# A change to a kernel

A Trainium2 kernel in raw Bass. Each change is traced through the code before it is run; then its result is given, and at the end why.

## The inputs

From the reference program:

~~~python
D_MODEL = 1024
BATCH = 1
SEQ = 256
DEPTH = 2
EPS = 1e-6
GLA_HEADS = 4
GLA_DK = 128
GLA_DV = 256
GLA_GATE_RANK = 16
GLA_GATE_TAU = 16.0
GLA_CHUNK = 64
GLA_PROJ = GLA_HEADS * (2 * GLA_DK + 2 * GLA_DV) + GLA_GATE_RANK
SWA_HEADS = 16
SWA_KV_HEADS = 4
SWA_GROUP = SWA_HEADS // SWA_KV_HEADS
SWA_HEAD_DIM = 64
SWA_WINDOW = 128
SWA_BLOCK = 128
ROT_DIM = SWA_HEAD_DIM // 4
ROPE_THETA = 500000.0
PEER_HEADS = 8
PEER_N_KEYS = 128
PEER_EXPERTS = PEER_N_KEYS * PEER_N_KEYS
PEER_TOPK = 16
PEER_QDIM = 256
PEER_BLOCK = 128
DEPTH_2 = 1
RET_HEADS = 4
RET_DK = 256
RET_DV = 256
RET_CHUNK = 128
MLA_HEADS = 8
MLA_NOPE = 128
MLA_ROPE = 64
MLA_V = 128
MLA_Q_LORA = 384
MLA_KV_LORA = 256
ATTN_BLOCK = 128
ROPE_THETA_2 = 10000.0
N_GROUPS = 4
EXPERTS_PER_GROUP = 8
TOP_K = 2
D_EXPERT = 256
RET_QK_W = RET_HEADS * RET_DK
RET_V_W = RET_HEADS * RET_DV
MLA_V_W = MLA_HEADS * MLA_V
IN_W = sum(SPLITS)
_drawn_inputs = setup_inputs
def setup_inputs(seed=0):
    out = dict(first_inputs(seed))
    for name, value in second_inputs(seed + 1).items():
        if name != "x":
            out[name + "_2"] = value
    return out
def setup_inputs(seed=0):
    import zlib
    import numpy as np
    out = dict(_drawn_inputs(seed))
    spreads = {}
    factors = {'norm_g': 3.077,
     'gla_b_g2': 3.75,
     'gla_norm_g': 5.56,
     'kv_mod_b': 4.792,
     'kv_norm_g': 8.0,
     'swa_sinks': 6.986,
     'norm1_2': 7.397,
     'norm2_2': 4.484,
     'q_norm_2': 8.0,
     'kv_norm_2': 8.0,
     'b_grp_2': 8.0,
     'b_exp_2': 6.089,
     'final_norm_2': 2.844}
    for name, (base, spread) in spreads.items():
        noise = np.random.default_rng([zlib.crc32(name.encode()), seed]).standard_normal(out[name].shape)
        drawn = base * np.exp(spread * noise) if base else spread * noise
        out[name] = __import__('jax').numpy.asarray(drawn.astype(out[name].dtype))
    for name, factor in factors.items():
        out[name] = (out[name] * factor).astype(out[name].dtype)
    return out
~~~

## The kernel

This version passes the check below. Parts that the changes do not touch are left out, as marked.

~~~python
from contextlib import ExitStack
import numpy as np
import concourse.bass as bass
from concourse import mybir
F32 = mybir.dt.float32
F32R = mybir.dt.float32r
I32 = mybir.dt.int32
U32 = mybir.dt.uint32
ALU = mybir.AluOpType
ACT = mybir.ActivationFunctionType
AX = mybir.AxisListType
P = 128
D = 1024
T = 256
DC = D // P
TT = T // P
# ... lines 17 to 21 left out
PH, NK, TOPK = 8, 128, 16
# ... lines 23 to 26 left out
NE = NG * EG
# ... lines 28 to 36 left out
CH = 1024
# ... lines 38 to 97 left out
def shape_constants():
# ... lines 99 to 103 left out
    c["iota"] = np.tile(r, (P, 1))
# ... lines 105 to 148 left out
def block_program(nc, stream, vecs, xin, pos, wg2, subk, consts, consts_g, consts_s, consts2, out):
    ctx = ExitStack()
    with ctx:
        def sb(name, shape, dt=F32):
            return ctx.enter_context(nc.sbuf_tensor(name, shape, dt))
# ... lines 154 to 176 left out
        ROUTE_TILE = 72
        arena = sb("arena", [P, ARENA])
        bank = [ctx.enter_context(nc.psum_tensor(f"bank{i}", [P, 512], F32)) for i in range(8)]
# ... lines 180 to 184 left out
        ident, ones, iota = C("ident"), C("ones"), C("iota")
# ... lines 186 to 198 left out
        def sem(name):
            if name not in sems:
                sems[name] = ctx.enter_context(nc.semaphore(name))
            return sems[name]
        counts = {}
        def signal(name):
            counts[name] = counts.get(name, 0) + 1
            return sem(name)
        def signalled(name):
            return counts[name]
# ... lines 209 to 224 left out
        def open_tile(name):
            n = tile_no[name] = len(tile_no)
            return bank[n % 4]
        def tile_of(name):
            return bank[tile_no[name] % 4]
        def full_sem(name):
            return full[tile_no[name] % 4]
        def filled(name):
            return tile_no[name] // 4 + 1
        def free_sem(name):
            return free[tile_no[name] % 4]
        def freed(name):
            return tile_no[name] // 4 + 2
        class Bag:
            pass
        G, R, A, S, M, E, B, G2 = (Bag() for _ in range(8))
# ... lines 241 to 262 left out
        R.subk = ph(2 * NK).rearrange("p (f n) -> p f n", f=2)
        R.q = ph(16 * T).rearrange("p (j t) -> p j t", j=16)
        R.s = ph(TT * 16 * NK).rearrange("p (a g n) -> p a g n", a=2, g=16)
        R.s2 = ph(16 * NK).rearrange("p (g n) -> p g n", g=16)
        R.v = ph(TT * 256).rearrange("p (a g k) -> p a g k", a=2, g=16)
        R.ix = ph(TT * 256).rearrange("p (a g k) -> p a g k", a=2, g=16)
        R.ixf = ph(TT * 256).rearrange("p (a g k) -> p a g k", a=2, g=16)
        R.cand = R.q[:, 0:8, :]
        R.cand2 = R.q[:, 8:16, :]
        R.cs = ph(128).rearrange("p (h k) -> p h k", h=PH)
        R.ci = ph(128).rearrange("p (h k) -> p h k", h=PH)
        R.ca = ph(128)
        R.cb = ph(128)
        R.caf = ph(128)
        R.cbf = ph(128)
        R.sum = ph(16)
        R.pick = ph(TT * 3 * 128).rearrange("p (a k n) -> p a k n", a=2, k=3)
# ... lines 280 to 289 left out
        S.k = ph(4 * T).rearrange("p (c t) -> p c t", c=4)
        S.v = ph(TT * 512).rearrange("p (a n) -> p a n", a=2)
        S.q = ph(8 * T).rearrange("p (c t) -> p c t", c=8)
        S.tmp = ph(T)
        S.cst = ph(NCS)
        S.h = ph(8 * T).rearrange("p (c t) -> p c t", c=8)
        S.mask, S.perm = S.cst[:, 0:384], S.cst[:, 384:384 + P]
# ... lines 297 to 637 left out
        def gla_pe(pe):
# ... lines 639 to 667 left out
            for n in range(NCH):
# ... lines 669 to 683 left out
                for h in range(GH if n < NCH - 1 else 0):
                    if n == 0:
                        pe.wait_ge(free_sem(f"g_kt{h}"), freed(f"g_kt{h}"))
                    ps = slice((n % 2) * GC, (n % 2 + 1) * GC)
                    t = open_tile(f"g_u{n}{h}")
# ... lines 689 to 691 left out
            for h in range(GH):
                pe.wait_ge(sem("g_sq"), h + 1)
                t = open_tile(f"g_ss{h}")
# ... lines 695 to 701 left out
        def peer_pe(pe, l):
# ... lines 703 to 708 left out
            for a in range(TT):
                for h in range(PH):
# ... lines 711 to 713 left out
                    t = open_tile(f"{n}_s{a}{h}")
                    pe.wait_ge(free_sem(f"{n}_s{a}{h}"), freed(f"{n}_s{a}{h}") - 1)
                    for half in range(2):
                        mm = pe.matmul(t[:, half * NK:(half + 1) * NK], R.q[:, 2 * h + half, a * P:(a + 1) * P],
                                       R.subk[:, half, :], start=True, stop=True)
                    mm.then_inc(full_sem(f"{n}_s{a}{h}"), 1)
            if l == 0:
# ... lines 721 to 736 stand in the diff
            pe.sem_inc(sem(f"{n}_parts_free"), HALVES)
            with pe.Fori(0, T // TURN) as it:
                for k in range(GROUPS):
                    pe.wait_ge(sem(f"{n}_table_free"), it * GROUPS + (k + 1))
# ... lines 741 to 745 left out
                    for s in range(4 * k, 4 * k + 4):
                        mm = pe.matmul(bank[4 + k][:, (s % 4) * P:(s % 4 + 1) * P], hot2[:, s, :].bitcast(F32),
# ... lines 748 to 752 left out
            pe.wait_ge(sem(f"{n}_gelu"), NK)
# ... lines 754 to 756 left out
        def up_pe(pe, l, first, last):
            n = f"p{l}"
            with pe.Fori(first // 4, last // 4) as it:
                for k in range(4):
                    for j in range(2):
# ... lines 762 to 764 left out
                        for q in range(4):
                            ws = slice(q * P, (q + 1) * P)
                            for i, (wp, hp) in enumerate(((0, 0), (0, 1), (1, 0))):
                                mm = pe.matmul(bank[k][:, 0:T], w[:, wp, ws], h_parts[:, hp, 4 * j + q, :],
# ... lines 769 to 773 left out
        def down_pe(pe, l):
            n = f"p{l}"
            for b in range(4, 8):
                pe.matmul(bank[b][:, 0:384], C("cols")[0:1, 5:6].broadcast_to([1, P]), cst[0:1, 0:384],
                          start=True, stop=False, skip_group_check=True)
                pe.matmul(bank[b][:, 384:512], C("cols")[0:1, 5:6].broadcast_to([1, P]), cst[0:1, 0:P],
                          start=False, stop=False, skip_group_check=True)
            with pe.Fori(0, NK // 16) as it:
                for k in range(16):
# ... lines 783 to 793 left out
                    if k % 4 == 3:
                        m = k // 4
                        pe.wait_ge(sem("mod_made"), it * 4 + (mod_number(MODS_DOWN[l][0]) + m + 1))
                        column(pe, bank[0][:, bass.ds(it * 4 + m, 1)], mod_parts(MODS_DOWN[l])[m]).then_inc(sem("mod_column"), 1)
            column(pe, bank[0][:, 511:512], ones).then_inc(sem(f"{n}_sum"), 1)
# ... lines 799 to 1092 left out
        def root_act(act, u, r):
# ... lines 1094 to 1097 left out
            else:
                act.wait_ge(sem("square_sum"), NORMS.index(u) + 1)
                act.activation(r, bank[7][:, 0:T], ACT.Ln, scale=1.0 / D, bias=eps_col).then_inc(signal("norm_ln"), 1)
# ... lines 1101 to 1107 left out
        def copy_act(act, dst, name, src=None, func=ACT.Copy):
            act.wait_ge(full_sem(name), filled(name))
# ... lines 1110 to 1123 left out
        def gla_act(act):
# ... lines 1125 to 1141 left out
            for h in range(GH):
                act.wait_ge(sem("g_o"), h + 1)
                if h >= 2:
                    act.wait_ge(full_sem(f"g_ss{h - 2}"), filled(f"g_ss{h - 2}"))
                act.activation(G.sq[:, h % 2, :, :], bank[4 + h][:, :].rearrange("p (e t) -> p e t", e=2),
# ... lines 1147 to 1149 left out
        def peer_act(act, l):
            n = f"p{l}"
            evict_split(act, evictions(act, f"peer{l}_q", f"{n}_q", lambda j: R.q[:, j, :], 16))
            for a in range(TT):
                for h in range(PH):
# ... lines 1155 to 1165 left out
            def gelu(i, k, count):
                act.wait_ge(sem(f"{n}_half_free"), HALVES + count)
                act.activation(W[:, i, :], bank[k][:, 0:T], ACT.Gelu).then_inc(sem(f"{n}_gelu"), 1)
            def tile_at(i):
                return 16 * ((base + i) // RING + 1)
            for i in range(3):
# ... lines 1172 to 1179 stand in the diff
                        high((k + 3) % 8, it * 16 + 2 * (k + 3), it * 32 + tile_at(k + 3), base)
            for i in range(NK - 8, NK):
                gelu(slice(i, i + 1), i % 4, 2 * (i + 1))
                if i + 3 < NK:
                    high((i + 3) % 8, 2 * (i + 3), tile_at(i + 3), base)
            act.wait_ge(sem(f"{n}_negated"), 1)
            for it in range(T // TURN):
                for i, k in enumerate(SCALED_G):
# ... lines 1188 to 1191 left out
                    for s in range(4 * k, 4 * k + 4):
                        tok = slice(it * TURN + s, it * TURN + s + 1)
# ... lines 1194 to 1216 left out
        def back_act(act, n):
            act.wait_ge(sem(f"{n}_sum"), 1)
            for a in range(4):
                act.activation(B.y[:, a, :], bank[4 + a][:, :], ACT.Copy).then_inc(signal(f"{n}_ysb"), 1)
# ... lines 1221 to 1234 left out
        def attention_copies_act(act, n, heads, outp):
            def out(h):
                act.wait_ge(full_sem(f"{n}_o{h}"), filled(f"{n}_o{h}"))
                outp(h, tile_of(f"{n}_o{h}")).then_inc(free_sem(f"{n}_o{h}"), 1)
                act.wait_ge(free_sem(f"{n}_o{h}"), freed(f"{n}_o{h}"))
            for h in range(heads):
                if h >= 2:
                    act.wait_ge(full_sem(f"{n}_o{h - 2}"), filled(f"{n}_o{h - 2}"))
# ... lines 1243 to 1258 left out
        def mix_act(act):
# ... lines 1260 to 1285 left out
            act.wait_ge(full_sem("r_s3"), filled("r_s3"))
# ... lines 1287 to 1309 left out
        def moe_act(act):
# ... lines 1311 to 1319 left out
            def silu(par, up_halves):
                act.wait_ge(sem("e_half_free"), up_halves)
                act.activation(E.sa[:, par, :], bank[2 * par][:, :], ACT.Silu).then_inc(sem("e_silu"), 1)
# ... lines 1323 to 1394 left out
        def mean_dve(dve, i, total, width, done, count):
            dve.tensor_scalar(mean[:, i, :], total, 1.0 / width, EPS, ALU.mult, ALU.add).then_inc(done, 1)
            dve.wait_ge(done, count)
        def root_dve(dve, u, r, t, n=1, out=None, m=None):
# ... lines 1399 to 1401 left out
            dve.tensor_tensor(t, r, r, ALU.mult).then_inc(signal("dve_step"), 1)
            dve.wait_ge(sem("dve_step"), signalled("dve_step"))
            dve.scalar_tensor_tensor(t, t, -0.5, m, ALU.mult, ALU.mult).then_inc(signal("dve_step"), 1)
            dve.wait_ge(sem("dve_step"), signalled("dve_step"))
            dve.scalar_tensor_tensor(r if out is None else out, t, 1.5, r, ALU.add, ALU.mult).then_inc(signal("dve_step"), 1)
            dve.wait_ge(sem("dve_step"), signalled("dve_step"))
        def inv_root_dve(dve, u, r, t, tiles, width):
            for i, tile in enumerate(tiles):
                dve.wait_ge(full_sem(tile), filled(tile))
                mean_dve(dve, i, tile_of(tile)[:, 0:T], width, free_sem(tile), freed(tile))
# ... lines 1412 to 1422 left out
        def norm_mid_dve(dve):
            norm_root_dve(dve, "mid")
            r1, r2 = rs[:, :], M.r[:, 0, :]
            dve.tensor_tensor(M.r[:, 1, :], r1, r1, ALU.mult).then_inc(signal("dve_step"), 1)
            dve.wait_ge(sem("dve_step"), signalled("dve_step"))
            dve.tensor_tensor(M.r[:, 1, :], bank[6][:, 0:T], M.r[:, 1, :], ALU.mult).then_inc(signal("dve_step"), 1)
            dve.wait_ge(sem("dve_step"), signalled("dve_step"))
# ... lines 1430 to 1435 left out
                dve.wait_ge(sem("dve_step"), signalled("dve_step"))
# ... lines 1437 to 1443 left out
                dve.tensor_copy(h_parts[:, 0, cs, :], src[:, cs, :]).then_inc(signal("dve_step"), 1)
                dve.wait_ge(sem("dve_step"), signalled("dve_step"))
# ... lines 1446 to 1453 left out
        def update_dve(dve, tile, gate, chunks=range(DC)):
            for c in chunks:
                dve.wait_ge(full_sem(f"{tile}{c}"), filled(f"{tile}{c}"))
                t = tile_of(f"{tile}{c}")
                dve.scalar_tensor_tensor(xT[:, c, :], t[:, 0:T], gate[:, c:c + 1], xT[:, c, :],
                                                      ALU.mult, ALU.add).then_inc(free_sem(f"{tile}{c}"), 1)
                dve.wait_ge(free_sem(f"{tile}{c}"), freed(f"{tile}{c}"))
        def wrap(dve, r, tmp):
            for op, lim, step in ((ALU.is_gt, PI_IN, -TWO_PI), (ALU.is_lt, -PI_IN, TWO_PI)):
                dve.tensor_scalar(tmp, r, lim, step, op, ALU.mult).then_inc(signal("dve_step"), 1)
                dve.wait_ge(sem("dve_step"), signalled("dve_step"))
                dve.tensor_tensor(r, r, tmp, ALU.add).then_inc(signal("dve_step"), 1)
                dve.wait_ge(sem("dve_step"), signalled("dve_step"))
            dve.tensor_scalar(r, r, PI_IN, -PI_IN, ALU.min, ALU.max).then_inc(signal("dve_step"), 1)
            dve.wait_ge(sem("dve_step"), signalled("dve_step"))
# ... lines 1469 to 1473 left out
        def first_mods_dve(dve, which):
            c_b = cact[:, 0:8].unsqueeze(2).broadcast_to([P, DC, P])
            for i in which:
# ... lines 1477 to 1482 left out
                for w in (512, 256):
                    dve.tensor_tensor(buf[:, 0:w], buf[:, 0:w], buf[:, w:2 * w], ALU.add).then_inc(signal("dve_step"), 1)
                    dve.wait_ge(sem("dve_step"), signalled("dve_step"))
                dve.tensor_tensor(first_part(i), buf[:, 0:P], buf[:, P:2 * P], ALU.add).then_inc(sem("first_made"), 1)
        def mod_dve(dve):
            dve.wait_ge(full_sem("mod"), filled("mod"))
            t = tile_of("mod")
            dve.tensor_tensor(modv[:, 0:FIRST_MODS], t[:, 0:FIRST_MODS], V("mod_b")[:, 0:FIRST_MODS], ALU.add).then_inc(free_sem("mod"), 1)
            dve.wait_ge(free_sem("mod"), freed("mod"))
            gains_dve(dve, ((0, "ng0a", 8),))
        def mods_dve(dve, g):
            dve.wait_ge(full_sem(f"mods{g}"), filled(f"mods{g}"))
            at = slice(8 * g, 8 * g + 8)
            dve.tensor_tensor(modv[:, at], tile_of(f"mods{g}")[:, 0:8], V("mod_b")[:, at], ALU.add).then_inc(free_sem(f"mods{g}"), 1)
            dve.wait_ge(free_sem(f"mods{g}"), freed(f"mods{g}"))
        def rope_dve(dve):
# ... lines 1499 to 1501 left out
            dve.tensor_copy(ang, posi).then_inc(signal("dve_step"), 1)
            dve.wait_ge(sem("dve_step"), signalled("dve_step"))
            dve.tensor_scalar(ang, ang, inv, None, ALU.mult).then_inc(signal("dve_step"), 1)
            dve.wait_ge(sem("dve_step"), signalled("dve_step"))
            dve.tensor_scalar(k.bitcast(I32), ang, 1.0 / TWO_PI, None, ALU.mult).then_inc(signal("dve_step"), 1)
            dve.wait_ge(sem("dve_step"), signalled("dve_step"))
            dve.tensor_copy(kf, k.bitcast(I32)).then_inc(signal("dve_step"), 1)
            dve.wait_ge(sem("dve_step"), signalled("dve_step"))
            for c in (C1, C2, C3):
                dve.scalar_tensor_tensor(ang, kf, -c, ang, ALU.mult, ALU.add).then_inc(signal("dve_step"), 1)
                dve.wait_ge(sem("dve_step"), signalled("dve_step"))
            wrap(dve, ang, kf)
            dve.tensor_scalar(rope_s[:, :], ang, 1.0, None, ALU.mult).then_inc(signal("dve_step"), 1)
            dve.wait_ge(sem("dve_step"), signalled("dve_step"))
            dve.tensor_scalar(rope_c[:, :], ang, TWO_PI / 4, None, ALU.add).then_inc(signal("dve_step"), 1)
            dve.wait_ge(sem("dve_step"), signalled("dve_step"))
# ... lines 1518 to 1520 left out
            dve.tensor_scalar(rope_s[:, :], rope_s[:, :], sign, None, ALU.mult).then_inc(signal("dve_step"), 1)
            dve.wait_ge(sem("dve_step"), signalled("dve_step"))
        def gains_dve(dve, which):
            for i, g, at in which:
                dve.scalar_tensor_tensor(gain[:, i, :], modv[:, at:at + 8], 1.0, V(g), ALU.add, ALU.mult).then_inc(signal("dve_step"), 1)
            dve.wait_ge(sem("dve_step"), signalled("dve_step"))
        def exp_dve(dve, dst, x, tmp, tmp2):
            k = tmp.bitcast(I32)
            dve.tensor_scalar(k, x, 1.0 / LN2, None, ALU.mult).then_inc(signal("dve_step"), 1)
            dve.wait_ge(sem("dve_step"), signalled("dve_step"))
            dve.tensor_copy(tmp2, k).then_inc(signal("dve_step"), 1)
            dve.wait_ge(sem("dve_step"), signalled("dve_step"))
            dve.scalar_tensor_tensor(x, tmp2, -LN2_HI, x, ALU.mult, ALU.add).then_inc(signal("dve_step"), 1)
            dve.wait_ge(sem("dve_step"), signalled("dve_step"))
            dve.scalar_tensor_tensor(x, tmp2, -LN2_LO, x, ALU.mult, ALU.add).then_inc(signal("dve_step"), 1)
            dve.wait_ge(sem("dve_step"), signalled("dve_step"))
            dve.tensor_scalar(k, tmp2, 127.0, None, ALU.add).then_inc(signal("dve_step"), 1)
            dve.wait_ge(sem("dve_step"), signalled("dve_step"))
            dve.tensor_scalar(k, k, 23, None, ALU.logical_shift_left).then_inc(signal("dve_step"), 1)
            dve.wait_ge(sem("dve_step"), signalled("dve_step"))
# ... lines 1541 to 1543 left out
            dve.tensor_scalar(dst, x, c[8], None, ALU.mult).then_inc(signal("dve_step"), 1)
            dve.wait_ge(sem("dve_step"), signalled("dve_step"))
            for i in range(7, 0, -1):
                dve.scalar_tensor_tensor(dst, dst, c[i], x, ALU.add, ALU.mult).then_inc(signal("dve_step"), 1)
                dve.wait_ge(sem("dve_step"), signalled("dve_step"))
            dve.scalar_tensor_tensor(dst, dst, 1.0, tmp, ALU.add, ALU.mult).then_inc(signal("dve_step"), 1)
            dve.wait_ge(sem("dve_step"), signalled("dve_step"))
        def gla_dve(dve):
            for h in range(GH):
                dve.wait_ge(full_sem(f"g_z{h}"), filled(f"g_z{h}"))
                t = tile_of(f"g_z{h}")
                dve.tensor_scalar(G.z[:, h, :], t[:, 0:T], V("gla_b")[:, h:h + 1], None, ALU.add).then_inc(free_sem(f"g_z{h}"), 1)
# ... lines 1556 to 1559 left out
            dve.scalar_tensor_tensor(G.z, G.z, 0.0, G.e, ALU.min, ALU.add).then_inc(signal("dve_step"), 1)
            dve.wait_ge(sem("dve_step"), signalled("dve_step"))
            for h in range(GH):
                dve.tensor_tensor_scan(G.b[:, h, :], G.cst[:, P:P + T], G.z[:, h, :], 0.0, ALU.mult, ALU.add).then_inc(signal("dve_step"), 1)
                dve.wait_ge(sem("dve_step"), signalled("dve_step"))
            dve.tensor_scalar(G.b, G.b, 1.0 / TAU, -87.0, ALU.mult, ALU.max).then_inc(signal("dve_step"), 1)
            dve.wait_ge(sem("dve_step"), signalled("dve_step"))
            exp_dve(dve, G.z, G.b, G.e, G.e2)
            dve.reciprocal(G.e, G.z).then_inc(signal("dve_step"), 1)
            dve.wait_ge(sem("dve_step"), signalled("dve_step"))
# ... lines 1570 to 1575 left out
            dve.tensor_copy(G.dec.rearrange("p h n -> p (h n)"), z4[:, :, GC - 1]).then_inc(signal("dve_step"), 1)
            dve.wait_ge(sem("dve_step"), signalled("dve_step"))
            dve.tensor_tensor(kd4, k4, z4[:, :, GC - 1:GC].broadcast_to([P, GH * NCH, GC]), ALU.mult).then_inc(signal("g_kd"), 1)
# ... lines 1579 to 1582 left out
            for h in range(GH):
                dve.wait_ge(full_sem(f"g_s{h}"), filled(f"g_s{h}"))
                t = tile_of(f"g_s{h}")
                dve.tensor_tensor(G.sm[:, h, :].rearrange("p (b t) -> p b t", b=2),
                                               t[:, 0:T].rearrange("p (b t) -> p b t", b=2),
                                               G.cst[:, 0:P].unsqueeze(1).broadcast_to([P, 2, P]), ALU.mult).then_inc(free_sem(f"g_s{h}"), 1)
# ... lines 1589 to 1595 left out
            for n in range(NCH - 1):
                for h in range(GH):
                    dve.wait_ge(full_sem(f"g_u{n}{h}"), filled(f"g_u{n}{h}"))
                    t = tile_of(f"g_u{n}{h}")
# ... lines 1600 to 1602 left out
                    else:
                        ins = dve.scalar_tensor_tensor(new, G.st[:, h, n % 2, :], G.dec[:, h, n:n + 1], t[:, 0:GDV],
                                                       ALU.mult, ALU.add)
# ... lines 1606 to 1608 left out
            dve.wait_ge(sem("dve_step"), signalled("dve_step"))
            for h in range(GH):
                dve.wait_ge(sem("g_sq"), h + 1)
                ins = dve.tensor_tensor(G.o[:, 2 * h:2 * h + 2, :], bank[4 + h][:, :].rearrange("p (e t) -> p e t", e=2),
# ... lines 1613 to 1615 left out
            for h in range(GH):
                dve.tensor_tensor(G.o[:, 2 * h:2 * h + 2, :], G.o[:, 2 * h:2 * h + 2, :],
                                  G.r[:, h:h + 1, :].broadcast_to([P, 2, T]), ALU.mult).then_inc(signal("g_y"), 1)
            for g in (3, 4):
                mods_dve(dve, g)
            gains_dve(dve, ((1, "ng0b", 32),))
# ... lines 1622 to 1634 stand in the diff
                    if g % 2 == 0:
                        dve.wait_ge(free_sem(f"{n}_s{a}{g // 2}"), freed(f"{n}_s{a}{g // 2}"))
                    ins = dve.max(v[:, g, 0:8], R.s[:, a, g, :])
                ins.then_inc(signal("dve_step"), 1)
                dve.wait_ge(sem("dve_step"), signalled("dve_step"))
# ... lines 1640 to 1643 left out
                dve.wait_ge(sem("dve_step"), signalled("dve_step"))
# ... lines 1645 to 1647 left out
                dve.wait_ge(sem("dve_step"), signalled("dve_step"))
# ... lines 1649 to 1651 left out
                dve.wait_ge(sem("dve_step"), signalled("dve_step"))
                dve.tensor_copy(ixf, ix).then_inc(signal("dve_step"), 1)
                dve.wait_ge(sem("dve_step"), signalled("dve_step"))
                if a == 0:
                    dve.wait_ge(free_sem(f"{n}_s{TT - 1}{PH - 1}"), freed(f"{n}_s{TT - 1}{PH - 1}"))
# ... lines 1657 to 1664 stand in the diff
                    ins = dve.max(R.cs[:, h, 0:8], R.cand[:, h, :])
                ins.then_inc(signal("dve_step"), 1)
                dve.wait_ge(sem("dve_step"), signalled("dve_step"))
                for h in range(PH):
                    dve.max_index(ci[:, h, 0:8], R.cs[:, h, 0:8], R.cand[:, h, :])
                    ins = dve.match_replace(R.cand2[:, h, :], R.cs[:, h, 0:8], R.cand[:, h, :], LOW)
                ins.then_inc(signal("dve_step"), 1)
                dve.wait_ge(sem("dve_step"), signalled("dve_step"))
                for h in range(PH):
                    ins = dve.max(R.cs[:, h, 8:16], R.cand2[:, h, :])
                ins.then_inc(signal("dve_step"), 1)
                dve.wait_ge(sem("dve_step"), signalled("dve_step"))
                for h in range(PH):
                    ins = dve.max_index(ci[:, h, 8:16], R.cs[:, h, 8:16], R.cand2[:, h, :])
# ... lines 1679 to 1682 left out
                dve.tensor_tensor(R.cs, R.cs, R.sum[:, 0:8].unsqueeze(2).broadcast_to([P, PH, TOPK]),
                                            ALU.subtract).then_inc(signal("dve_step"), 1)
                dve.wait_ge(sem("dve_step"), signalled("dve_step"))
                weights = R.pick[:, a, 2, :]
# ... lines 1687 to 1692 left out
                dve.wait_ge(sem("dve_step"), signalled("dve_step"))
                dve.tensor_scalar(R.cb.bitcast(U32), cif, 15, None, ALU.bitwise_and).then_inc(signal("dve_step"), 1)
                dve.wait_ge(sem("dve_step"), signalled("dve_step"))
                dve.tensor_copy(R.caf, R.ca.bitcast(U32)).then_inc(signal("dve_step"), 1)
# ... lines 1697 to 1713 stand in the diff
                dve.reciprocal(R.sum[:, 8:16], R.sum[:, 0:8]).then_inc(signal("dve_step"), 1)
                dve.wait_ge(sem("dve_step"), signalled("dve_step"))
                dve.tensor_tensor(w3, w3,
# ... lines 1717 to 1727 stand in the diff
                dve.wait_ge(sem(f"{n}_hot_free"), it * GROUPS + (GROUPS + k + 1))
                part = W[:, :, bass.ds(it * TURN + 4 * k, 4)]
                dve.tensor_tensor(part, part, bank[4 + k][:, :].rearrange("p (t i) -> p i t", t=4),
                                  ALU.mult).then_inc(sem(f"{n}_table_free"), 1)
            iota_p, gates_p = bank[0][:, 0:P], bank[0][:, P:P + T]
            dve.tensor_copy(iota_p, iota)
            dve.tensor_copy(gates_p, route[:, 2, :]).then_inc(signal("dve_step"), 1)
            dve.wait_ge(sem("dve_step"), signalled("dve_step"))
            def ones2(it, k):
                dve.wait_ge(sem(f"{n}_hot_free"), it * GROUPS + (k + 1))
                dve.tensor_tensor(hot2[:, 4 * k:4 * k + 4, :], iota_p.unsqueeze(1).broadcast_to([P, 4, P]),
                                  route[:, 1, bass.ds(it * TURN + 4 * k, 4)].unsqueeze(2).broadcast_to([P, 4, P]),
                                  ALU.is_equal).then_inc(sem(f"{n}_hot2"), 1)
            def picked(it):
# ... lines 1742 to 1744 left out
                dve.scalar_tensor_tensor(part, part, 0.0, gates_p[:, bass.ds(it * TURN + 4 * k, 4)].unsqueeze(2)
                                         .broadcast_to([P, 4, P]), ALU.is_equal, ALU.mult).then_inc(sem(f"{n}_picked_hot"), 1)
# ... lines 1747 to 1775 left out
            dve.tensor_tensor(modv[:, lo:hi], bank[0][:, 0:hi - lo], V("mod_b")[:, lo:hi], ALU.add).then_inc(sem(f"{n}_mods"), 1)
# ... lines 1777 to 1779 left out
        def softmax_dve(dve, n, heads, scale, mask, sinks):
            for g in range(heads // HG):
                gs = slice(g * HG, (g + 1) * HG)
                for h in range(g * HG, (g + 1) * HG):
                    dve.wait_ge(full_sem(f"{n}_s{h}"), filled(f"{n}_s{h}"))
# ... lines 1785 to 1789 left out
                dve.tensor_reduce(A.m[:, 1, gs], A.p[:, gs, P:3 * P], AX.X, ALU.max).then_inc(signal("dve_step"), 1)
# ... lines 1791 to 1800 left out
            for g in range(heads // HG):
                gs = slice(g * HG, (g + 1) * HG)
                dve.wait_ge(sem(f"{n}_exp"), (g + 1) * HG)
                if sinks is not None:
                    dve.wait_ge(sem("w_sink"), g + 1)
                    dve.tensor_tensor(A.l[:, :, gs], A.l[:, :, gs], A.m[:, :, gs], ALU.add).then_inc(signal("dve_step"), 1)
# ... lines 1807 to 1813 left out
        def rotate_dve(dve, x, tile, cos, sin, tmp, name):
            dve.wait_ge(full_sem(tile), filled(tile))
# ... lines 1816 to 1820 left out
            dve.tensor_tensor(x, x, tmp, ALU.add).then_inc(signal(name), 1)
            dve.wait_ge(sem(name), signalled(name))
        def swa_dve(dve):
# ... lines 1824 to 1833 left out
            for a in range(TT):
                dve.wait_ge(full_sem(f"kv_v0{a}"), filled(f"kv_v0{a}"))
# ... lines 1836 to 1854 left out
        def mix_dve(dve):
# ... lines 1856 to 1876 left out
            def latent_means():
                for i, (u, width) in enumerate((("cq", QL), ("ckv", KVL))):
                    tile = f"n{u}_ss"
                    dve.wait_ge(full_sem(tile), filled(tile))
                    mean_dve(dve, i, tile_of(tile)[:, 0:T], width, free_sem(tile), freed(tile))
# ... lines 1882 to 1909 left out
            for h in range(RH):
                dve.wait_ge(full_sem(f"r_s{h}"), filled(f"r_s{h}"))
# ... lines 1912 to 1915 left out
            for h in range(RH):
                dve.wait_ge(full_sem(f"r_mean{h}"), filled(f"r_mean{h}"))
                t = tile_of(f"r_mean{h}")
                y = M.y[:, 2 * h:2 * h + 2, :]
                dve.scalar_tensor_tensor(y, t[:, 0:T].unsqueeze(1).broadcast_to([P, 2, T]), -1.0 / 256, y,
                                                      ALU.mult, ALU.add).then_inc(free_sem(f"r_mean{h}"), 1)
# ... lines 1922 to 1938 left out
            def scale_out(cs):
                for c in cs:
                    dve.wait_ge(full_sem(f"r_o{c}"), filled(f"r_o{c}"))
# ... lines 1942 to 1947 left out
            for c in range(DC):
                dve.wait_ge(full_sem(f"m_out{c}"), filled(f"m_out{c}"))
# ... lines 1950 to 1952 left out
                dve.tensor_tensor(M.mg[:, c, :], M.gr[:, c, :], M.gm[:, c, :], ALU.add).then_inc(sem("merged"), 1)
            update_dve(dve, "mix", mod(112 + 16))
        def moe_dve(dve):
# ... lines 1956 to 1958 left out
            for a in range(TT):
                dve.wait_ge(full_sem(f"e_l{a}"), filled(f"e_l{a}"))
                t = tile_of(f"e_l{a}")
                dve.tensor_tensor(E.l[:, a, :], t[:, 0:NG + NE], V("rb"), ALU.add).then_inc(free_sem(f"e_l{a}"), 1)
# ... lines 1963 to 1982 left out
            dve.tensor_tensor(E.oh, bc(E.if8[:, :, 0:1], NG), iota_b(NG), ALU.is_equal).then_inc(signal("dve_step"), 1)
# ... lines 1984 to 1988 left out
            dve.tensor_tensor(t4, l4, E.oh.unsqueeze(3).broadcast_to([P, TT, NG, EG]), ALU.mult).then_inc(signal("dve_step"), 1)
            dve.wait_ge(sem("dve_step"), signalled("dve_step"))
            dve.tensor_reduce(E.g8, E.tmp.rearrange("p a (g e) -> p a e g", g=NG), AX.X, ALU.add).then_inc(signal("dve_step"), 1)
# ... lines 1992 to 1996 left out
            dve.tensor_reduce(E.w[:, :, 1:2], E.x8[:, :, 0:NG], AX.X, ALU.add).then_inc(signal("dve_step"), 1)
            dve.wait_ge(sem("dve_step"), signalled("dve_step"))
            dve.wait_ge(sem("e_vexp"), 1)
            dve.scalar_tensor_tensor(E.w[:, :, 4:5], E.w[:, :, 0:1], 1.0, E.w[:, :, 1:2], ALU.add, ALU.mult).then_inc(signal("dve_step"), 1)
# ... lines 2001 to 2005 left out
            for k, dst in ((0, E.ew), (1, E.ew2)):
                dve.tensor_tensor(dst, bc(E.if8[:, :, k:k + 1], EG), iota_b(EG), ALU.is_equal).then_inc(signal("dve_step"), 1)
# ... lines 2008 to 2010 left out
            dve.tensor_tensor(E.ew, E.ew, E.ew2, ALU.add).then_inc(signal("dve_step"), 1)
            dve.wait_ge(sem("dve_step"), signalled("dve_step"))
            dve.tensor_tensor(E.gate.rearrange("p a (g e) -> p a g e", g=NG),
                                        E.oh.unsqueeze(3).broadcast_to([P, TT, NG, EG]),
                                        E.ew.unsqueeze(2).broadcast_to([P, TT, NG, EG]), ALU.mult).then_inc(signal("e_gate"), 1)
# ... lines 2016 to 2033 left out
            def add_up(e, k, expert, step, summed):
                dve.wait_ge(sem("e_half_free"), step(2 * k + e + HALVES - 1))
                dve.wait_ge(sem("e_summed"), summed + 2 * (e + 1))
                for a in range(TT):
                    n = 2 * a + e
                    dve.scalar_tensor_tensor(B.y[:, n, :], bank[4 + n][:, :], E.gate[:, a, expert], B.y[:, n, :],
                                             ALU.mult, ALU.add).then_inc(sem("e_summed"), 1)
# ... lines 2041 to 2060 left out
            for e in (30, 31):
                expert(6 * e - 2, (e - 1) % 2, e, same, slice(e - 2, e - 1), 4 * (e - 2))
            hidden(1, NE)
            lows((6 * NE - 2, 6 * NE - 1), same)
            last = slice(NE - 2, NE - 1)
# ... lines 2066 to 2068 left out
            for e in range(2):
                add_up(e, 6 * NE, slice(NE - 1, NE), same, 4 * (NE - 1))
            mods_dve(dve, 19)
            update_dve(dve, "e_y", mod(112 + 40))
        def peer_pool(pool, l):
            n, base = f"p{l}", MO[f"peer{l}_u"][0]
            with pool.Fori(0, NK // 4) as it:
                for k in range(4):
                    for j in range(2):
                        half = 2 * k + j
                        pool.wait_ge(sem(f"{n}_high"), it * 8 + (half + 1))
# ... lines 2080 to 2087 stand in the diff
                    pool.tensor_tensor(hot1[:, 4 * k:4 * k + 4, :], iota.unsqueeze(1).broadcast_to([P, 4, P]),
                                       route[:, 0, bass.ds(it * TURN + 4 * k, 4)].unsqueeze(2).broadcast_to([P, 4, P]),
                                       ALU.subtract).then_inc(sem(f"{n}_diff"), 1)
            pool.wait_ge(sem(f"{n}_hot_free"), GROUPS + T // 4)
            seg = MODS_DOWN[l]
            first, j0 = (0, 2)[l], mod_number(seg[0])
            c_b = cact[:, 0:8].unsqueeze(2).broadcast_to([P, DC, P])
            c2_b = cact[:, 8:16].unsqueeze(2).broadcast_to([P, DC, P])
# ... lines 2096 to 2111 left out
        def mod_pool(pool, seg, i, j, c_b, it=None):
# ... lines 2113 to 2118 left out
            pool.tensor_tensor(buf[:, 0:512], buf[:, 0:512], buf[:, 512:1024], ALU.add).then_inc(sem("mod_step"), 1)
            pool.wait_ge(sem("mod_step"), step(2))
            pool.tensor_tensor(buf[:, 0:256], buf[:, 0:256], buf[:, 256:512], ALU.add).then_inc(sem("mod_step"), 1)
# ... lines 2122 to 2127 left out
            pool.tensor_tensor(part, buf[:, 0:P], buf[:, P:2 * P], ALU.add).then_inc(sem("mod_made"), 1)
# ... lines 2129 to 2179 left out
def layout(x):
# ... lines 2181 to 2221 left out
    w3 = x["w3_2"][0].reshape(NE, DC, P, 2, P).transpose(0, 3, 2, 1, 4).reshape(NE, 2, P, CH)
# ... lines 2223 to 2261 left out
~~~

## The check

Each version is built for the chip and then run in the instruction-level simulator with its race detector on. The run must end, and the outputs must be finite and agree with the reference within bounds. A version can fail by a data race, a semaphore race, a deadlock, NaN or inf, wrong values, a read of memory that it has not written, or a refusal by the build. The simulator fills memory that was never written with NaN and refuses most reads of bytes that still belong to an earlier tile.

## Change 1, to the kernel above

~~~diff
--- before.py
+++ after.py
@@ -721,16 +721,11 @@
                 pe.wait_ge(free_sem("mods6"), freed("mods6"))
             pe.sem_inc(sem(f"{n}_half_free"), HALVES)
             up_pe(pe, l, 0, ROUTE_TILE)
-            pe.wait_ge(sem(f"{n}_gelu"), ROUTE_TILE)
             for a in range(TT):
                 pe.wait_ge(sem(f"{n}_picked"), a + 1)
-                t = open_tile(f"{n}_rt{a}")
-                pe.wait_ge(free_sem(f"{n}_rt{a}"), freed(f"{n}_rt{a}") - 1)
                 for k in range(3):
-                    mm = pe.transpose(t[:, k * P:(k + 1) * P], R.pick[:, a, k, :], ident)
-                mm.then_inc(full_sem(f"{n}_rt{a}"), 1)
-            for a in range(TT):
-                pe.wait_ge(free_sem(f"{n}_rt{a}"), freed(f"{n}_rt{a}"))
+                    mm = pe.transpose(bank[4 + a][:, k * P:(k + 1) * P], R.pick[:, a, k, :], ident)
+                mm.then_inc(sem(f"{n}_turned"), 1)
             up_pe(pe, l, ROUTE_TILE, NK)
             pe.sem_inc(sem(f"{n}_hot_free"), GROUPS)
             pe.sem_inc(sem(f"{n}_table_free"), GROUPS)
@@ -1172,8 +1167,7 @@
                 high(i, 2 * i, tile_at(i), base)
             for first, last in ((0, ROUTE_TILE), (ROUTE_TILE, NK - 8)):
                 if first:
-                    for a in range(TT):
-                        act.wait_ge(free_sem(f"{n}_rt{a}"), freed(f"{n}_rt{a}"))
+                    act.wait_ge(sem(f"{n}_picked"), TT)
                 with act.Fori(first // 8, last // 8) as it:
                     for k in range(8):
                         gelu(bass.ds(it * 8 + k, 1), k % 4, it * 16 + 2 * (k + 1))
@@ -1622,13 +1616,16 @@
             update_dve(dve, "g_out", mod(16))
         def peer_dve(dve, l):
             n = f"p{l}"
-            iota16 = iota[:, 0:TOPK]
+            iota16 = bank[7][:, 0:TOPK]
+            values_p = bank[7][:, TOPK:TOPK + 256].rearrange("p (g k) -> p g k", g=16)
             parts_dve(dve, n, f"{l}b")
             for j in range(2, 16):
                 split_lows(dve, f"peer{l}_q", j)
             if l == 0:
                 for g in (5, 6):
                     mods_dve(dve, g)
+            dve.tensor_copy(iota16, iota[:, 0:TOPK]).then_inc(signal("dve_step"), 1)
+            dve.wait_ge(sem("dve_step"), signalled("dve_step"))
             for a in range(TT):
                 v, ix, ixf = R.v[:, a], R.ix[:, a].bitcast(U32), R.ixf[:, a]
                 for g in range(16):
@@ -1657,8 +1654,11 @@
                 v4 = v.rearrange("p (h f) k -> p h f k", f=2)
                 i4 = ixf.rearrange("p (h f) k -> p h f k", f=2)
                 c4 = R.cand.rearrange("p h (x y) -> p h x y", x=TOPK)
+                p4 = values_p.rearrange("p (h f) k -> p h f k", f=2)
+                dve.tensor_copy(values_p, v).then_inc(signal("dve_step"), 1)
+                dve.wait_ge(sem("dve_step"), signalled("dve_step"))
                 dve.tensor_tensor(c4, v4[:, :, 0, :].unsqueeze(3).broadcast_to([P, PH, TOPK, TOPK]),
-                                             v4[:, :, 1, :].unsqueeze(2).broadcast_to([P, PH, TOPK, TOPK]), ALU.add).then_inc(signal("dve_step"), 1)
+                                             p4[:, :, 1, :].unsqueeze(2).broadcast_to([P, PH, TOPK, TOPK]), ALU.add).then_inc(signal("dve_step"), 1)
                 dve.wait_ge(sem("dve_step"), signalled("dve_step"))
                 ci = R.ci.bitcast(U32)
                 for h in range(PH):
@@ -1697,17 +1697,22 @@
                 dve.wait_ge(sem("dve_step"), signalled("dve_step"))
                 dve.tensor_copy(R.cbf, R.cb.bitcast(U32)).then_inc(signal("dve_step"), 1)
                 dve.wait_ge(sem("dve_step"), signalled("dve_step"))
-                for f, (rank, wide) in enumerate(((R.caf, R.cand), (R.cbf, R.cand2))):
-                    w3 = wide.rearrange("p h (k x) -> p (h k) x", x=TOPK)
-                    w4 = wide.rearrange("p h (k x) -> p h k x", x=TOPK)
-                    dve.tensor_tensor(w3, rank.unsqueeze(2).broadcast_to([P, P, TOPK]),
-                                                 iota16.unsqueeze(1).broadcast_to([P, P, TOPK]), ALU.is_equal).then_inc(signal("dve_step"), 1)
-                    dve.wait_ge(sem("dve_step"), signalled("dve_step"))
-                    dve.tensor_tensor(w4, w4, i4[:, :, f, :].unsqueeze(2).broadcast_to(
-                        [P, PH, TOPK, TOPK]), ALU.mult).then_inc(signal("dve_step"), 1)
-                    dve.wait_ge(sem("dve_step"), signalled("dve_step"))
-                    dve.tensor_reduce(R.pick[:, a, f, :], w3, AX.X, ALU.add).then_inc(signal("dve_step"), 1)
-                    dve.wait_ge(sem("dve_step"), signalled("dve_step"))
+                for f, rank in enumerate((R.caf, R.cbf)):
+                    rank3 = rank.rearrange("p (h k) -> p h k", h=PH)
+                    for i in range(PH // 2):
+                        hs = slice(2 * i, 2 * i + 2)
+                        wide = bank[4 + i % 3][:, :]
+                        w4 = wide.rearrange("p (h k x) -> p h k x", h=2, k=TOPK)
+                        dve.tensor_tensor(w4, rank3[:, hs, :].unsqueeze(3).broadcast_to([P, 2, TOPK, TOPK]),
+                                          iota16.unsqueeze(1).unsqueeze(1).broadcast_to([P, 2, TOPK, TOPK]), ALU.is_equal)\
+                           .then_inc(signal("dve_step"), 1)
+                        dve.wait_ge(sem("dve_step"), signalled("dve_step"))
+                        dve.tensor_tensor(w4, w4, i4[:, hs, f, :].unsqueeze(2).broadcast_to([P, 2, TOPK, TOPK]), ALU.mult)\
+                           .then_inc(signal("dve_step"), 1)
+                        dve.wait_ge(sem("dve_step"), signalled("dve_step"))
+                        dve.tensor_reduce(R.pick[:, a, f, 2 * i * TOPK:(2 * i + 2) * TOPK],
+                                          wide.rearrange("p (k x) -> p k x", x=TOPK), AX.X, ALU.add).then_inc(signal("dve_step"), 1)
+                        dve.wait_ge(sem("dve_step"), signalled("dve_step"))
                 w3 = weights.rearrange("p (h k) -> p h k", h=PH)
                 dve.tensor_reduce(R.sum[:, 0:8], w3, AX.X, ALU.add).then_inc(signal("dve_step"), 1)
                 dve.wait_ge(sem("dve_step"), signalled("dve_step"))
@@ -1717,11 +1722,10 @@
                                             R.sum[:, 8:16].unsqueeze(2).broadcast_to([P, PH, TOPK]), ALU.mult).then_inc(signal(f"{n}_picked"), 1)
                 dve.wait_ge(sem(f"{n}_picked"), signalled(f"{n}_picked"))
             for a in range(TT):
-                dve.wait_ge(full_sem(f"{n}_rt{a}"), filled(f"{n}_rt{a}"))
-                t = tile_of(f"{n}_rt{a}")
+                dve.wait_ge(sem(f"{n}_turned"), a + 1)
                 dve.tensor_copy(route[:, :, a * P:(a + 1) * P],
-                                             t[:, 0:384].rearrange("p (k t) -> p k t", k=3)).then_inc(free_sem(f"{n}_rt{a}"), 1)
-                dve.wait_ge(free_sem(f"{n}_rt{a}"), freed(f"{n}_rt{a}"))
+                                bank[4 + a][:, 0:384].rearrange("p (k t) -> p k t", k=3)).then_inc(sem(f"{n}_route"), 1)
+            dve.wait_ge(sem(f"{n}_route"), TT)
             dve.tensor_scalar(mean[:, 3, :], route[:, 2, :], -1.0, None, ALU.mult).then_inc(sem(f"{n}_negated"), 1)
             dve.wait_ge(sem(f"{n}_gelu"), NK)
             def apply_tables(it, k):
@@ -2080,8 +2084,7 @@
                         w = w_parts[half % HALVES]
                         pool.tensor_tensor(w[:, 1, :], ring[(base + k) % RING][:, j * 512:(j + 1) * 512],
                                            w[:, 0, :].bitcast(F32), ALU.subtract).then_inc(sem(f"{n}_low"), 1)
-            for a in range(TT):
-                pool.wait_ge(free_sem(f"{n}_rt{a}"), freed(f"{n}_rt{a}"))
+            pool.wait_ge(sem(f"{n}_route"), TT)
             with pool.Fori(0, T // TURN) as it:
                 for k in range(GROUPS):
                     pool.wait_ge(sem(f"{n}_hot_free"), it * GROUPS + (k + 1))
~~~

### Trace

1. The diff, hunk by hunk.
 - `peer_pe`: drops the wait on `{n}_gelu` for 72, the tiles `{n}_rt0` and `{n}_rt1`, and their free waits. Transposes now go to `bank[4 + a][:, 0:384]` and increment `{n}_turned`.
 - `peer_act`: the wait before the second gelu loop becomes `{n}_picked` >= 2.
 - `peer_dve` head: `iota16` moves to `bank[7][:, 0:16]` and `values_p` is `bank[7][:, 16:272]`. A copy of the iota is added.
 - candidate sum: copies `v` to `values_p`, which becomes the second input.
 - rank lookup: the scratch moves from `R.cand`/`R.cand2` to `bank[4 + i % 3]`, four pieces of two heads for each f.
 - route copy: waits on `{n}_turned`, reads `bank[4 + a]`, increments `{n}_route`.
 - `peer_pool`: waits on `{n}_route` >= 2 in place of the two tile semaphores.

2. Shapes. `values_p` ends at column 272 of 512. `wide` is [P, 512] and splits as 2 x 16 x 16 = 512. For i = 0 the pick slice is 0:32, for i = 3 it is 96:128, and `wide` as (k x) with x = 16 gives k = 32. `rank3[:, hs, :]` is [P, 2, 16], unsqueezed on the right and broadcast to [P, 2, 16, 16]. `i4[:, hs, f, :]` is [P, 2, 16], unsqueezed at 2. Every index fits.

3. Operands. The Trainium skill's PSUM page says that a VectorE instruction given two PSUM tensor inputs reads the second as zeros. The candidate sum has `v4` in SBUF and `p4` in PSUM. `is_equal` has `rank3` in SBUF and `iota16` in PSUM. The multiply has `w4` in PSUM and `i4` in SBUF. The reduce has one input. There is never more than one PSUM input, and the outputs into PSUM are fp32, so the operands are legal. All scratch is written before it is read: each piece's `is_equal` fills 512 columns, and a `dve_step` wait follows each instruction.

4. Bank 7. Can the iota copy meet an older reader? The printed one is `act.activation(r, bank[7][:, 0:T], ACT.Ln ...)`, which produces the norm used by the hidden parts and so by the scores. The copy stands after `parts_dve` and `split_lows`, and the former makes the hidden parts from that norm. The waits inside those helpers are left out. `up_pe` writes `bank[k][:, 0:T]` with k in 0..3, and open tiles are `bank[n % 4]`, so neither enters banks 4 to 7. `down_pe` and the table matmuls on banks 4 to 7 come after the transposes in PE order. The table matmuls of `bank[4 + k]` with k = 3 reach bank 7 after `{n}_picked` 2, when the DVE has made its last read of `iota16` and `values_p`. No fault is printed here.

5. The removed gelu wait. It kept the `rt` tiles off banks 0..3 while gelus were still reading them. Transposes no longer use those banks, so it is not needed for them. The second `up_pe` continues the same bank rotation; its waits per tile are in left-out lines. Dropping two names per layer from `tile_no` shifts later tiles by two, and by four after the second layer, but `filled`, `freed`, `full_sem` and `free_sem` all derive from the same number, so producers and consumers shift together.

6. ACT's new wait. Question: can gelu tile 72 overwrite `R.pick` before PE has read it, if `W` shares memory with R? The first gelu of the second loop is at it = 9, k = 0, and needs `{n}_half_free` >= HALVES + 146. The first `up_pe` supplies tiles 0..71, 144 halves; halves 145 and 146 come from the second `up_pe`, which stands after both transposes on PE. The tensor page states that MATMULs start and complete in program order, and a PE transpose is a MATMUL. So the transposes' reads of `R.pick` are finished. The DVE's other R scratch is finished by `{n}_picked` = 2. This closes.

7. Deadlock. PE finishes tiles 0..71 with ACT and Pool, waits for `picked` 1 and 2, which the DVE gives without waiting on `turned`, and increments `turned` once after each. The DVE then passes `turned` 1 and 2, and `route` reaches 2. ACT's wait for `picked` 2 depends on the DVE alone. Pool's wait for `route` 2 stands after its low loop over all 128 tiles, and neither the ACT loop nor the second `up_pe` depends on `route`. No cycle appears.

8. Bank 4, first trip, a = 0. The DVE runs f = 0 with i = 0, 1, 2, 3 on banks 4, 5, 6, 4, then f = 1 the same way. Then it increments `{n}_picked` to 1. PE, once through 72 tiles and at `pe.wait_ge(sem(f"{n}_picked"), 1)`, writes `bank[4 + a][:, k * P:(k + 1) * P]` = bank 4, columns 0:384, with three transposes. The a = 0 scratch accesses are before the increment, so this side is ordered.

9. Bank 4, second trip, a = 1. The DVE does not stop after `picked` = 1: it waits only for its own increment and goes to a = 1. There `wide = bank[4 + i % 3][:, :]` is again bank 4 for i = 0 and i = 3, written by `is_equal`, multiplied in place and read by the reduce, for both f. Question: does anything put these after or before PE's a = 0 transposes? The only DVE waits on the transposes are `dve.wait_ge(sem(f"{n}_turned"), a + 1)`, which stand in the separate loop after both routing passes. PE's wait is for `picked` 1, not 2. The a = 1 waits printed in the pass are the score tiles' `free_sem`, which concern PE work issued before `up_pe`, and the DVE's own steps. Nothing orders the two engines on bank 4.

10. What follows. If PE comes early, transposes of a = 0 land in bank 4 and the DVE's a = 1 scratch overwrites columns 0:512 before the copy to `route[:, :, 0:128]`, giving wrong routes. If both act together, the PSUM page describes a bank collision between TensorE and VectorE. If PE is slow with its 72 tiles and comes after `picked` 2, the values are right, but only by timing: the semaphores do not require it. An order of both safe kinds would also need the copy before the second pass, and the copy is after it.

11. Bank 5. PE's a = 1 transposes wait for `picked` 2, after the last DVE use of bank 5 scratch, and the DVE's copy of bank 4 can overlap PE's write of bank 5, which is another bank. That is ordered, as is the read of each bank through `turned`. The later table matmuls overwrite bank 4 for k = 0 only after Pool has passed `route` 2, since they need `hot` tensors built from `route`.

12. Weighing. The operands, shapes, waits of ACT and Pool and the semaphore counts hold. The unordered pair is PE's transpose of a = 0 into bank 4 against the DVE's a = 1 scratch in bank 4. It exists on every schedule as a missing order, and a race detector should meet it before any output is compared. Wrong values would be the second symptom, on fast-PE schedules. The forecast is a data race on PSUM bank 4.

Verdict before the run: it fails with a data race (chance of passing: 8 in 100).

### Result

The version failed with a data race.

~~~text
PsumBankConflict: PSUM bank conflict (core 0): PE WRITE(bank4) and the earlier DVE READ(bank4) both use PSUM bank 4, partitions 0-31, and nothing orders them: the earlier instruction is DVE instruction #535 and engine PE is only synchronized with DVE instructions through #366.
Prior Instruction I-15488 : DVE TensorReduce wait:S[dve_step]>=195 out=[dt.float32@arena_set+31856:[[32768, 128], [1, 32]]] in=[dt.float32@bank4_set:[[512, 128], [16, 32], [1, 16]]] op=AluOpType.add axis=AxisListType.X  update:S[dve_step]++1
Current Instruction I-3029 :  PE Matmult wait:S[p0_picked]>=1 out=[dt.float32@bank4_set:[[512, 128], [1, 128]]] in=[dt.float32@cst_set:[[392, 128], [1, 128]], dt.float32@arena_set+31248:[[32768, 128], [1, 128]]] start_tensor_calc=True stop_tensor_calc=True is_transpose=True tile_size=(128, 128) tile_position=(0, 0) 
~~~

## Trying a fix

Step 9 found it: PE's transpose after `p0_picked` >= 1 writes bank 4, while DVE's reduce #535 reads it and PE is synchronized only through #366. The repair needs a bank for `a = 0` that pass 1 leaves alone; scratch on banks 5 and 6 supplies it.

~~~diff
--- before.py
+++ after.py
@@ -1702,5 +1702,5 @@
                     for i in range(PH // 2):
                         hs = slice(2 * i, 2 * i + 2)
-                        wide = bank[4 + i % 3][:, :]
+                        wide = bank[5 + i % 2][:, :]
                         w4 = wide.rearrange("p (h k x) -> p h k x", h=2, k=TOPK)
                         dve.tensor_tensor(w4, rank3[:, hs, :].unsqueeze(3).broadcast_to([P, 2, TOPK, TOPK]),
~~~

Bank 4 now has no DVE scratch, so the `a = 0` transposes need no order against pass 1. Bank 5 scratch ends before `picked` 2, which the `a = 1` transposes await. Alternating two banks is safe because every step is followed by a `dve_step` wait. The main risk is a second fault that the first hid: the tile numbers shift, and the waits behind later users of banks 0 to 3 are left out. Chance of passing: 80 in 100.

The patched version passed the check.

The run confirms that banks 5 and 6 suffice for the scratch and that the feared second fault from the shifted tile numbers does not appear; the patched version was not run on a chip. The patch cures the fault. It gives up the third scratch bank, and keeps the `a = 0` transposes free to run beside the second routing pass. Another place to mend is PE's wait, raised to `TT` before the first transpose, at the cost of that overlap.

## Why change 1 failed

The message's rule is that PE and DVE both use PSUM bank 4, partitions 0-31, and nothing orders them; the Trainium skill's PSUM page says that a TensorE write and a VectorE access in one bank and quadrant at once raise an error. Before the change the lookup used `R.cand` and `R.cand2` in SBUF, so it shared no PSUM bank with the transposes. A chip could be harmed: a collision if they overlap, or transposed routes overwritten by scratch before the route copy. No run shown here tells whether that timing occurs on a chip.

The trace in hindsight. The forecast was right. Step 9 decided it.

One false reason, in step 10: "An order of both safe kinds would also need the copy before the second pass". One order is enough. Transposes held until both passes are over would be safe with the copy where it stands. The patched version also keeps the copy after both passes, and its `a = 0` transposes need no order against the second pass, because its scratch leaves bank 4 alone.

Step 4 also errs in calling the norm activation the printed reader of bank 7: `gla_act` and `gla_dve` read `bank[4 + h]` with h = 3, and `back_act` reads `bank[4 + a]` with a = 3. Its finding of no fault at bank 7 is not contradicted by the run that passed.

The counts in steps 2 and 8 recompute: 272 columns, 512 per piece, banks 4, 5, 6, 4. Steps 4 and 5 rest partly on left-out waits in `parts_dve`, `split_lows` and `up_pe`, and step 6 on the increments of `{n}_half_free` inside `up_pe`, which are not printed either. The pass settles those doubts for the simulator. It also bears out step 11 on bank 5, which in the patched version holds scratch for i = 0 and i = 2.

To carry over. When scratch moves into a PSUM bank that another engine also writes, check every loop pass that touches the bank, not just the pass whose result the other engine consumes. Where the two share a bank and quadrant, each pass must be ordered against the other engine's write: either the write waits for the pass, or the pass waits for the write and for the last read of what it wrote.
